# A change to a kernel

A Trainium2 kernel in raw Bass. Each change is traced through the code before it is run; then its result is given, and at the end why.

## The inputs

From the reference program:

~~~python
D_MODEL = 1024
BATCH = 1
SEQ = 256
DEPTH = 1
SB_HEADS = 8
SB_HEAD_DIM = 64
MLA_HEADS = 8
QK_NOPE_DIM = 64
QK_ROPE_DIM = 32
V_HEAD_DIM = 64
Q_LORA_RANK = 256
KV_LORA_RANK = 128
SB_WIDTH = SB_HEADS * SB_HEAD_DIM
MLA_WIDTH = MLA_HEADS * V_HEAD_DIM
D_MIX = SB_WIDTH + MLA_WIDTH
IN_COLS = 3 * SB_WIDTH + Q_LORA_RANK + KV_LORA_RANK + QK_ROPE_DIM
D_FF = 2816
CONV_WIDTH = 3
PLE_DIM = 256
Q_BLOCK = 128
ROPE_THETA = 10000.0
NORM_EPS = 1e-6
MAX_POS_OFFSET = 4096
CHUNK = 64
D_MIX_2 = D_MODEL
C_CONV = D_MIX_2 // 4
CONV_WIDTH_2 = 31
N_HEADS = 8
HEAD_DIM = 64
D_ATT = N_HEADS * HEAD_DIM
D_Q_LAT = 256
D_KV_LAT = 128
IDX_HEADS = 8
IDX_DIM = 64
TOPK_MAX = 256
C_POOL = D_MIX_2 // 4
POOL_WINDOWS = (2, 4, 8, 16)
POOL_GROUP = C_POOL // 4
N_GROUPS = 4
EXPERTS_PER_GROUP = 8
N_EXPERTS = N_GROUPS * EXPERTS_PER_GROUP
D_EXPERT = 512
MOE_BLOCK = 128
EPS = 1e-6
IN_SPLITS = (C_CONV, C_CONV, D_Q_LAT, D_KV_LAT, IDX_HEADS * IDX_DIM, IDX_DIM, IDX_HEADS, C_POOL)
def setup_inputs(seed=0):
    out = dict(first_inputs(seed))
    for name, value in second_inputs(seed + 1).items():
        if name != "x":
            out[name + "_2"] = value
    return out
def setup_inputs(seed=0):
    import zlib
    import numpy as np
    out = dict(_drawn_inputs(seed))
    spreads = {}
    factors = {'conv_b': 6.183,
     'g_ple_gate': 5.526,
     'b_ple_gate': 8.0,
     'norm1_g_2': 8.0,
     'conv_b_2': 52.749,
     'conv_ln_g_2': 8.0,
     'conv_ln_b_2': 50.986,
     'q_norm_g_2': 8.0,
     'kv_norm_g_2': 8.0,
     'w_uq_2': 3.159,
     'w_uk_2': 3.061,
     'pool_scale_2': 5.623,
     'norm2_g_2': 5.33,
     'router_g_b_2': 8.0,
     'router_e_b_2': 8.0}
    for name, (base, spread) in spreads.items():
        noise = np.random.default_rng([zlib.crc32(name.encode()), seed]).standard_normal(out[name].shape)
        drawn = base * np.exp(spread * noise) if base else spread * noise
        out[name] = __import__('jax').numpy.asarray(drawn.astype(out[name].dtype))
    for name, factor in factors.items():
        out[name] = (out[name] * factor).astype(out[name].dtype)
    return out
~~~

## The kernel

This version passes the check below. Parts that the changes do not touch are left out, as marked.

~~~python
import math
import itertools
import concourse.bass as bass
from concourse import mybir
from contextlib import ExitStack
import numpy as np
F32 = mybir.dt.float32
F32R = mybir.dt.float32r
I32 = mybir.dt.int32
ALU = mybir.AluOpType
ACT = mybir.ActivationFunctionType
AX = mybir.AxisListType
S = 256
# ... lines 14 to 16 left out
SLOT = 4096
EPS = 1e-6
BIG = 1e30
GONE = -3.4e38
OUTSIDE = -3.0e38
MAGIC = 12582912.0
C1 = 6.28125
# ... lines 24 to 30 stand in the diff
]
COL = {}
NCOLS = 0
# ... lines 34 to 40 stand in the diff
    CON[_n] = (NCON, _c)
    NCON += _c
STREAM = ([("win", 1), ("win", 3), ("win", 2), ("wqkv", 0)] + [("modw", j) for j in range(7)] + [("wo", 0), ("wo", 1), ("wup", 0), ("modw", 7)]
          + [("wup", j) for j in range(1, 11)] + [("wdown", j) for j in range(6)] + [("wple", 0), ("wgate", 0), ("wgate", 1)]
          + [("modw", j) for j in range(8, 12)] + [("win2", j) for j in range(4)] + [("wsm2", 0), ("wout2", 0), ("wout2", 1)]
          + [("exps", j) for j in (0, 1, 2, 4, 5, 10, 11, 12, 13, 14, 15, 16)] + [("exps", j) for j in range(19, 96)])
PLACE = dict(zip(STREAM, itertools.chain((1, 2, 3, 4, 5), itertools.cycle((0, 1, 2, 3, 6, 4, 5)))))
BEFORE = {x: y for i, x in enumerate(STREAM) for y in [z for z in STREAM[:i] if PLACE[z] == PLACE[x]][-1:]}
# ... lines 49 to 59 left out
    def then_inc(self, signal, *key):
        signal.value += signal.step
        signal.at[key[0] if len(key) == 1 else key] = signal.value
        if self.ins is not None:
            self.ins.then_inc(signal.sem, signal.step)
        return (signal.sem, signal.value)
# ... lines 66 to 69 left out
    def wait_ge(self, *marks):
        for mark in marks:
            if mark is None:
                continue
            sem, value = mark
            if value > self.passed.get(id(sem), 0):
                self.passed[id(sem)] = value
                if self.e is not None:
                    self.e.wait_ge(sem, value)
    def matmul(self, o, l, r, start, stop):
        return Issue(self.e and self.e.matmul(o, l, r, start=start, stop=stop, skip_group_check=True))
# ... lines 81 to 92 left out
    def tensor_scalar(self, o, a, s1, s2, op0, op1=None):
        if op1 is None:
            return Issue(self.e and self.e.tensor_scalar(o, a, s1, None, op0))
        return Issue(self.e and self.e.tensor_scalar(o, a, s1, s2, op0, op1))
# ... lines 97 to 100 left out
    def memset(self, o, v):
        return Issue(self.e and self.e.memset(o, v))
# ... lines 103 to 111 left out
    def dma_start(self, o, i):
        return Issue(self.e and self.e.dma_start(o, i))
def build(nc, A, out):
    with ExitStack() as ctx:
        def sb(name, shape, dt=F32):
            return ctx.enter_context(nc.sbuf_tensor(name, shape, dt))
        def sem(name):
            return ctx.enter_context(nc.semaphore(name))
        with nc.sbuf_tensor("ring_front", [128, 6 * SLOT], F32):
# ... lines 121 to 127 stand in the diff
        sq = sb("sq", [128, 2048])
        yT = sb("yT", [128, 2048])
        with nc.sbuf_tensor("fr", [128, 17408], F32R) as fr:
            pass
        ar = sb("ar", [128, 17408])
        cols = sb("cols", [128, NCOLS])
        con = sb("con", [128, NCON])
        flag = sb("flag", [128, 1], I32)
        rb = sb("rb", [128, 2, S])
        sd = sb("sd", [128, 2, S])
        misc = sb("misc", [128, 304])
        ps = ctx.enter_context(nc.psum_tensor("ps", [128, 8, 512], F32))
        made = {}
        def signals(name):
            made[name] = tuple(Signal(sem(f"{e}_{name}")) for e in ("pe", "act", "dve", "pool"))
            return made[name]
        pe_in, act_in, dve_in, pool_in = signals("in")
        pe_stick, act_stick, dve_stick, pool_stick = signals("stick")
        pe_lat, act_lat, dve_lat, pool_lat = signals("lat")
# ... lines 147 to 154 left out
        pe_conv, act_conv, dve_conv, pool_conv = signals("conv")
        pe_out2, act_out2, dve_out2, pool_out2 = signals("out2")
        pe_route, act_route, dve_route, pool_route = signals("route")
        pe_exp, act_exp, dve_exp, pool_exp = signals("exp")
# ... lines 159 to 165 stand in the diff
        over_in = [Signal(sem(f"over_ring{i}"), 16) for i in range(RING)]
        over_stored = Signal(sem("over_stored"), 16)
        def slot(name, j):
            i = PLACE[name, j]
            return ring[:, i * SLOT:(i + 1) * SLOT]
        def loaded(name, j, half=0):
            return ring_in[PLACE[name, j]][name, j, half]
        def col(name, k=0, n=1):
            o = COL[name][0] + k
            return cols[:, o:o + n]
# ... lines 176 to 178 left out
        def tile(buf, k, o=0):
            return buf[:, o + k * S:o + (k + 1) * S]
        def bank(b, lo=0, hi=512):
            return ps[:, b, lo:hi]
        def half(b, m):
            return ps[:, b, m * S:m * S + S]
# ... lines 185 to 194 left out
        ident, ntri, ones = cn("ident"), cn("ntri"), cn("ones")
# ... lines 196 to 198 left out
        qm, km, vm = 7680, 9728, 11776
# ... lines 200 to 202 left out
        oT, lat = hT, yT
        pos_i = ar[:, 15360:15360 + S].bitcast(I32)
        rx0 = ar[:, rxo:rxo + S]
        x_hi, x_lo = fr[:, qm:qm + 2048], fr_r[:, 0:2048]
        cm = yT[:, 1536:1920]
        cmv = by(cm, 128)[:, 0:3:2, :]
        rcol, silu_c, mod, small = misc[:, 4:6], misc[:, 8:16], misc[:, 256:304], misc[:, 16:48]
        R, R2, RS = slice(64, 96), slice(64, 128), slice(96, 128)
        OB = (6, 7)
        part_place = [fr[:, vm:vm + 1024], fr_r[:, 2048:3072], fr_r[:, 3072:4096], fr[:, wT:wT + 1024], fr[:, vS:vS + 1024],
                      fr[:, 15360:16384]]
# ... lines 214 to 220 stand in the diff
            return slot("win", j)[:, step * k:step * k + n], buf[:, 0:n], buf[:, 512:512 + n]
        OX, OW = (0, 2048), [4096, 5120] + [7680 + 1024 * k for k in range(6)]
        WO_ORDER = [(0, 0), (0, 1), (0, 2), (0, 3), (1, 0), (1, 1), (1, 2), (1, 3)] + [(n, k) for n in range(2) for k in range(4, 8)]
        def wo_part(n, k):
# ... lines 225 to 229 left out
        partial, fac, mt, dg = misc[:, 56:60], misc[:, 72:78], yT, rb[:, 0, :]
# ... lines 231 to 238 left out
        DOWN_ORDER = [(f, n) for f in range(20) for n in range(2)] + [(f, n) for n in range(2) for f in (20, 21)]
        def down_src(f, n):
            return slot("wdown", f // 4)[:, (f % 4) * 1024 + 512 * n:(f % 4) * 1024 + 512 * n + 512]
        pT, eT, brow = 0, 512, 2560
# ... lines 243 to 270 left out
        sums = ar[:, 768:1024]
# ... lines 272 to 301 left out
        rco = CON["rcount"][0]
# ... lines 303 to 332 left out
        def tensor(pe):
# ... lines 334 to 344 left out
            def mod_slot(j, *free):
                b = 4 if j // 4 else 5
                pe.wait_ge(loaded("modw", j), pool_mod["cond", j // 8], *free)
# ... lines 348 to 353 left out
            def mod_total(s, *free):
                pe.wait_ge(dve_mod["sum", s], *free)
                for c in range(4):
                    t = pe.matmul(ps[:, 5, 4 * c:4 * c + 4], ar[:, modp + 128 * c:modp + 128 * c + 128], ident[:, 0:128:32], True, True)
                t.then_inc(pe_mod, "total", s)
# ... lines 359 to 364 stand in the diff
                    t = pe.matmul(half(4 + m // 2, m % 2), ring[:, 512 * k + 128 * m:512 * k + 128 * m + 128], tile(hT, k),
                                  k == 0 and m % 2 == 0, k == 7)
# ... lines 367 to 374 stand in the diff
                    pe.wait_ge(act_in["hi", "k", k], dve_in["x_lo", k])
                    for p in range(3):
                        if p == 2:
                            pe.wait_ge(dve_in["lo", "k", k])
                        for m in group:
# ... lines 380 to 385 stand in the diff
                        t = pe.matmul(ps[:, 1, j:j + 1], rx0[:, 128 * j:128 * j + 128], ones[:, 0:1], True, True)
                    t.then_inc(pe_in, "rcol")
            def stick_scores(i, *free):
                b = 2 * (i % 2)
                pe.wait_ge(dve_in["q", i // 2], dve_in["k", i // 2], *free)
                for par in range(2):
                    rows = slice(64 * par, 64 * par + 64)
# ... lines 393 to 396 left out
            def stick_weights(i):
# ... lines 398 to 405 left out
                t.then_inc(pe_stick, "sums", i)
# ... lines 407 to 414 left out
            stick_scores(0, act_in["root"], dve_in["rcol"])
            stick_scores(1)
            pe.wait_ge(dve_in["q", 1])
            for k in range(8):
                _, wh, wl = part("lat", k)
                pe.wait_ge(act_lat["hi", "lat", k])
# ... lines 421 to 434 stand in the diff
                _, wh, wl = part("v", k)
                pe.wait_ge(act_lat["hi", "v", k])
                if k == 0:
                    pe.wait_ge(dve_lat["kr"], dve_in["k", 1])
                for p in range(3):
                    if p == 2:
                        pe.wait_ge(dve_lat["lo", "v", k])
                    for j in range(2):
                        x = (x_lo if p == 1 else x_hi)[:, S * k + 128 * j:S * k + 128 * j + 128]
                        t = pe.matmul(bank(7 - j), x, wl if p == 2 else wh, k == 0 and p == 0, k == 7 and p == 2)
                        if p == 2 and k == 7:
                            t.then_inc(pe_lat, "v7", j)
                if k < 7:
                    t.then_inc(pe_lat, "v", k)
                if k == 3:
# ... lines 450 to 452 left out
                    t.then_inc(pe_lat, "norm", 0)
                    pe.wait_ge(act_lat["sq", 1])
                    pe.matmul(half(5, 0), ones, tile(sq, 0, 1024), True, True).then_inc(pe_lat, "norm", 1)
# ... lines 456 to 460 left out
            for i in range(4):
                b = (4, 5, OB[1], OB[0])[i]
                pe.wait_ge(loaded("wqkv", 0), *((act_lat["root", 0], act_lat["root", 1]), (), (act_lat["v", 0],), (act_stick["o", 0],))[i])
# ... lines 464 to 468 left out
                t.then_inc(pe_lat, "qm", i)
# ... lines 470 to 472 left out
            for i in range(4):
                b = 4 + i % 2
                pe.wait_ge(dve_lat["kvn"], *(((act_lat["qm", i], dve_lat["qm", i]) if i < 2 else (act_lat["km", i - 2],))))
                pe.matmul(half(b, 0), slot("wqkv", 0)[:, KVU + 128 * i:KVU + 128 * i + 128], ar[:, kvn:kvn + S],
                          True, True).then_inc(pe_lat, "km", i)
            for j in range(2):
                pe.wait_ge(act_lat["km", 2 + j])
                pe.matmul(bank(4 + j), ar[:, kvn + 128 * j:kvn + 128 * j + 128], slot("wqkv", 0)[:, KVU + 512:KVU + 1024],
                          True, True).then_inc(pe_lat, "vm", j)
# ... lines 482 to 490 left out
            def mla_scores(i):
                pe.wait_ge(act_lat["qm", 3], dve_lat["qm", 3], act_lat["km", 3], pool_lat["kr"],
# ... lines 493 to 533 left out
            def out_products(j, n, ks):
                o = bank(2 * j + n)
                for k in ks:
                    _, wh, wl = wo_part(n, k)
# ... lines 538 to 577 left out
            for j in range(11):
                for k in range(8):
                    wh, wl = weight_place(8 * j + k)
# ... lines 581 to 593 left out
            def down(f, j, n):
                wh, wl = weight_place(DOWN_ORDER.index((f, n)))
# ... lines 596 to 618 left out
            def gate(j, n, k):
                _, wh, wl = gate_part(n, k)
# ... lines 621 to 864 left out
            for g in range(GROUPS):
                x0 = 1024 * (g % 2)
# ... lines 867 to 920 left out
            for i in range(5):
                lo, n = (256 * i, 256) if i < 3 else (768 + 128 * (i - 3), 128)
                pe.wait_ge(loaded("exps", 12 * END + 8 + i) if i < 3 else landed[f"half{i - 3}"]["all"],
                           dve_end["y", i - 2] if i > 1 else None)
                b = 2 + i % 2
                for k in range(4):
                    for q in range(4):
                        o = last_place(i) + column_place(i, q, k)
                        t = pe.matmul(ps[32 * q:32 * q + 32, b, 0:n], ar[:, aT + 128 * k + 32 * q:aT + 128 * k + 32 * q + 32],
                                      ring[:, o:o + n], k == 0, k == 3)
# ... lines 931 to 936 left out
                              False, True).then_inc(pe_end, "sum", j, i)
        def scalar(act):
            def row_root(o, i, dim):
# ... lines 940 to 946 stand in the diff
                act.activation(sq[:, 1024 * i:1024 * i + 1024], xT[:, 1024 * i:1024 * i + 1024], ACT.Square).then_inc(act_in, "sq", i)
                for k in range(4 * i, 4 * i + 4):
                    act.wait_ge(dve_in["h", k])
                    act.copy(tile(x_hi, k), tile(hT, k)).then_inc(act_in, "x_hi", k)
            act.wait_ge(landed["cols"]["all"])
            act.activation(silu_c, col("c", 0, 8), ACT.Silu).then_inc(act_mod, "silu")
            for k in range(6):
                if k == 5:
                    act.wait_ge(dve_in["pos"])
                rounded("k", k, act_in)
            act.wait_ge(pe_in["sums"])
            act.copy(sd[:, 0, :], half(0, 0)).then_inc(act_in, "sums")
            act.wait_ge(pe_in["total"], dve_in["eps"])
            row_root(sd[:, 0, :], half(0, 1), 32 * 1024).then_inc(act_in, "root")
            for i, dst in enumerate((sinT, cosT)):
                act.wait_ge(dve_in["angle", i])
                act.activation(ar[R2, dst:dst + S], ar[R2, dst:dst + S], ACT.Sin).then_inc(act_in, "table", i)
            act.tables("natural_log_exp_and_others")
            for k in range(6, 8):
                act.wait_ge(pe_in["k", k - 6, 0])
                rounded("k", k, act_in)
            for k in range(6):
                act.wait_ge(pe_in["k", k + 2, 0 if k < 5 else 2])
                rounded("lat", k, act_lat)
            def stick_logs(i):
# ... lines 972 to 976 left out
                act.wait_ge(t, pe_stick["sums", i - 2] if i > 1 else None)
                act.activation(l, a, ACT.Ln, bias=1.0).then_inc(act_stick, "ln", i)
            def stick_exp(i):
                act.wait_ge(pe_stick["sums", i], pe_stick["values", i - 2] if i > 1 else None)
# ... lines 981 to 988 left out
            for k in range(6, 8):
                act.wait_ge(pe_lat["lat", k - 6])
                rounded("lat", k, act_lat)
            for k in range(5):
                act.wait_ge(pe_lat["lat", k + 2])
                rounded("v", k, act_lat)
            act.wait_ge(dve_lat["lat"])
            act.activation(sq[:, 0:512], lat[:, 0:512], ACT.Square).then_inc(act_lat, "sq", 0)
            act.wait_ge(dve_lat["kvlat"])
            act.activation(sq[:, 1024:1280], lat[:, 512:768], ACT.Square).then_inc(act_lat, "sq", 1)
            stick_exp(0)
            stick_exp(1)
            for k in range(5, 8):
                act.wait_ge(pe_lat["v", k - 5])
                rounded("v", k, act_lat)
            for i, dim in enumerate((256, 128)):
                act.wait_ge(pe_lat["norm", i])
                row_root(sd[:, i, :], half(4 + i, 0), dim).then_inc(act_lat, "root", i)
            act.wait_ge(pe_lat["v7", 1], dve_in["rcol"])
# ... lines 1008 to 1012 left out
            def query_top(i):
                act.wait_ge(pe_lat["qm", i])
# ... lines 1015 to 1039 left out
            def out_rounded(n, k):
                src, hi, _ = wo_part(n, k)
# ... lines 1042 to 1048 left out
                act.copy(tile(fr, k, OX[0]), tile(hT, k)).then_inc(act_wo, "x_hi", k)
# ... lines 1050 to 1124 left out
                act.copy(tile(fr, k, XH), tile(yT, k)).then_inc(act_up, "x_hi", k)
# ... lines 1126 to 1165 left out
            def gate_rounded(n, k):
                src, hi, _ = gate_part(n, k)
# ... lines 1168 to 1266 left out
            def dsa_out(p):
                act.wait_ge(pe_soft["dsa", "values", 2 * p + 1], dve_conv["ckv"])
                act.copy(yT[:, 512 + 512 * p:1024 + 512 * p], bank(OB[p])).then_inc(act_out2, "at", p)
            shares("dsa", 0, dsa_s[0], 0.125)
            act.wait_ge(pe_out2["pool", 1])
            for c in range(2):
                act.copy(tile(yT, 6 + c), half(5, c), col("pool_scale", c)).then_inc(act_out2, "pool", c)
# ... lines 1274 to 1283 left out
            for k in range(8):
                act.wait_ge(dve_out2["x", k], pe_out2["squares", k - 4] if k > 3 else None)
                act.activation(tile(sq, k % 4), tile(xT, k), ACT.Square).then_inc(act_out2, "xsq", k)
            act.wait_ge(pe_out2["squares", 7], act_out2["at", 1], pool_conv["pm"], pool_conv["rwg"])
            act.copy(sums, half(ST, 0)).then_inc(act_route, "sums")
            act.wait_ge(pe_route["cols"])
            row_root(misc[:, 112:114], ps[:, ST, S:S + 2], 32 * 1024).then_inc(act_route, "root")
            act.wait_ge(dve_route["rh"], pe_out2["logits", 7])
            for n in (0, 2, 1, 3):
                act.wait_ge(pe_route["tokens", n])
                act.copy(yT[:, 512 * n:512 * n + 512], bank(TOKB[n]), misc[:, 114 + n // 2:115 + n // 2]).then_inc(act_route, "h", n)
# ... lines 1295 to 1331 left out
            act.wait_ge(dve_end["total"])
# ... lines 1333 to 1336 left out
                act.copy(o, o, whole[:, 4 + j:5 + j]).then_inc(act_end, "out", j)
        def vector(dve):
            def rest(signal, name, k, ready):
                src, hi, lo = part(name, k)
# ... lines 1341 to 1351 stand in the diff
            pf, kk = ar[R2, rt:rt + S], ar[R2, rt + S:rt + 2 * S]
            dve.wait_ge(landed["pos"]["all"])
            t = dve.tensor_copy(pf, pos_i[R2, :]).then_inc(dve_in, "pos")
            dve.wait_ge(t, landed["con"]["all"])
            t = dve.tensor_scalar(pf, pf, con[R2, CON["freq"][0]:CON["freq"][0] + 1], None, ALU.mult).then_inc(dve_in, "freq")
            for i, (add, dst) in enumerate(((0.0, sinT), (0.25, cosT))):
                o = ar[R2, dst:dst + S]
                dve.wait_ge(t)
                t = dve.tensor_scalar(kk, pf, 1.0 / (2 * math.pi), add, ALU.mult, ALU.add).then_inc(dve_in, "turns", i)
                dve.wait_ge(t)
                t = dve.tensor_scalar(kk, kk, MAGIC, MAGIC, ALU.add, ALU.subtract).then_inc(dve_in, "whole", i)
                dve.wait_ge(t)
                t = dve.scalar_tensor_tensor(o, kk, -C1, pf, ALU.mult, ALU.add).then_inc(dve_in, "less1", i)
                dve.wait_ge(t)
                t = dve.scalar_tensor_tensor(o, kk, -C2, o, ALU.mult, ALU.add).then_inc(dve_in, "less2", i)
                dve.wait_ge(t)
                t = dve.scalar_tensor_tensor(o, kk, -C3, o, ALU.mult, ALU.add).then_inc(dve_in, "less3", i)
                dve.wait_ge(t)
                t = dve.tensor_scalar(o, o, add * 2 * math.pi, 3.1415925, ALU.add, ALU.min).then_inc(dve_in, "below", i)
                dve.wait_ge(t)
                t = dve.tensor_scalar(o, o, -3.1415925, None, ALU.max).then_inc(dve_in, "angle", i)
            for k in range(6):
                rest(dve_in, "k", k, act_in["hi", "k", k])
            dve.wait_ge(act_in["root"])
            dve.reciprocal(rx0, sd[:, 0, :]).then_inc(dve_in, "rx")
            dve.wait_ge(pe_in["q", 7], dve_in["rx"])
            for j in range(2):
                o = ar[:, qT + 512 * j:qT + 512 * j + 512]
                dve.scalar_tensor_tensor(by(o, S), by(bank(4 + j), S), 0.125, wide(rx0, 2), ALU.mult, ALU.mult).then_inc(dve_in, "q", j)
            o = ar[R2, sinT:sinT + S]
            dve.wait_ge(act_in["table", 0])
            dve.tensor_scalar(o, o, con[R2, CON["sign"][0]:CON["sign"][0] + 1], None, ALU.mult).then_inc(dve_in, "sin")
# ... lines 1384 to 1387 left out
            dve.wait_ge(pe_in["rcol"])
            dve.tensor_scalar(rcol, ps[:, 1, 0:2], 1.0 / 128, None, ALU.mult).then_inc(dve_in, "rcol")
            for k in range(3, 5):
                rest(dve_lat, "lat", k, act_lat["hi", "lat", k])
            for j in range(2):
                o = ar[:, kT + 512 * j:kT + 512 * (j + 1)]
                dve.wait_ge(pe_in["k", 7, 2 * j])
                dve.tensor_tensor(by(o, S), by(bank(6 + j), S), wide(rx0, 2), ALU.mult).then_inc(dve_in, "k", j)
# ... lines 1396 to 1403 left out
            for k in range(6, 8):
                rest(dve_lat, "lat", k, act_lat["hi", "lat", k])
            for k in range(5):
                rest(dve_lat, "v", k, act_lat["hi", "v", k])
            dve.wait_ge(pe_lat["lat", 7])
            t = dve.tensor_tensor(by(lat[:, 0:512], S), by(bank(4), S), wide(rx0, 2), ALU.mult).then_inc(dve_lat, "lat")
# ... lines 1410 to 1416 stand in the diff
            t = dve.tensor_tensor(kr, kr, kr2, ALU.add).then_inc(dve_lat, "kr_sum")
            dve.wait_ge(t)
            dve.tensor_tensor(kr, kr, rx0[R, :], ALU.mult).then_inc(dve_lat, "kr_norm")
            for k in range(5, 8):
                rest(dve_lat, "v", k, act_lat["hi", "v", k])
            for i in range(2):
                dve.wait_ge(act_lat["root", i])
                dve.reciprocal(rb[:, i, :], sd[:, i, :]).then_inc(dve_lat, "r", i)
            dve.wait_ge(dve_lat["r", 0], landed["cols"]["all"])
            for k in range(2):
                dve.scalar_tensor_tensor(tile(ar, k, qn), tile(lat, k), col("g_q_lat", k), rb[:, 0, :], ALU.mult, ALU.mult).then_inc(dve_lat, "qn", k)
            dve.wait_ge(dve_lat["r", 1])
            dve.scalar_tensor_tensor(ar[:, kvn:kvn + S], lat[:, 512:768], col("g_kv_lat"), rb[:, 1, :], ALU.mult, ALU.mult).then_inc(dve_lat, "kvn")
# ... lines 1430 to 1432 left out
            x2 = by(ar[R, o:o + 512], S)
            cb = ar[R, cosT:cosT + S].rearrange("p (o t) -> p o t", o=1).broadcast_to([32, 2, S])
            sb_ = ar[RS, sinT:sinT + S].rearrange("p (o t) -> p o t", o=1).broadcast_to([32, 2, S])
            for i in range(4):
                b = (4, 5, OB[1], OB[0])[i]
                x1 = by(ar[R, qm + 512 * i:qm + 512 * i + 512], S)
                dve.wait_ge(pe_lat["qm", i])
                dve.tensor_tensor(x1, by(ps[R, b, :], S), cb, ALU.mult).then_inc(dve_lat, "q_cos", i)
                dve.wait_ge(dve_lat["qm", i - 1] if i else None)
                t = dve.tensor_tensor(x2, by(ps[RS, b, :], S), sb_, ALU.mult).then_inc(dve_lat, "q_sin", i)
                dve.wait_ge(t)
                dve.tensor_tensor(x1, x1, x2, ALU.add).then_inc(dve_lat, "qm", i)
            for j in range(2):
                dve.wait_ge(pe_lat["vm", j])
                dve.tensor_copy(ar[:, vm + 512 * j:vm + 512 * j + 512], bank(4 + j)).then_inc(dve_lat, "vm", j)
# ... lines 1448 to 1465 left out
            def mod_sum(s):
                dve.wait_ge(pe_mod["slot", 4 * s + 3], pe_mod["total", s - 1] if s else None)
                dve.tensor_copy(ar[:, modp:modp + 512], bank(4 if s else 5)).then_inc(dve_mod, "sum", s)
            def mod_total(s):
                turned = ps[:, 5, 0:16].rearrange("p (c q) -> p q c", q=4)
                o, mb = (x.rearrange("p (q c) -> p q c", c=4) for x in (mod[:, 16 * s:16 * s + 16], col("mod_b", 16 * s, 16)))
                dve.wait_ge(pe_mod["total", s])
# ... lines 1473 to 1477 left out
            def out_input(k):
                hi, lo = (tile(fr, k, o) for o in OX)
                dve.wait_ge(act_wo["x_hi", k])
                dve.tensor_tensor(lo, tile(hT, k), hi.bitcast(F32), ALU.subtract).then_inc(dve_wo, "x_lo", k)
            def group_factor(g):
                dve.wait_ge(act_wo["root", g])
                dve.reciprocal(rb[:, g, :], sd[:, g, :]).then_inc(dve_wo, "r", g)
            def group_norm(k):
                g = k // 4
                dve.wait_ge(dve_wo["r", g], act_stick["osq", 1] if g == 0 else act_wo["osq", 1])
                dve.scalar_tensor_tensor(tile(hT, k), tile(hT, k), col("g_grp", k), rb[:, g, :], ALU.mult, ALU.mult).then_inc(dve_wo, "norm", k)
# ... lines 1489 to 1553 left out
                    dve.scalar_tensor_tensor(tile(yT, k), tile(xT, k), col("g_pre_ffn", k), half(3, 0), ALU.mult, ALU.mult).then_inc(dve_up, "h", k)
# ... lines 1555 to 1730 left out
            dve.tensor_scalar(low, cn("iota"), -1000.0, None, ALU.add).then_inc(dve_route, "low")
# ... lines 1732 to 1808 left out
        def gpsimd(pool):
# ... lines 1810 to 1828 left out
            t = pool.tensor_copy(ar[R, km:km + 2048].rearrange("p (h t) -> p h t", t=S),
                                 ar[R, rt:rt + S].rearrange("p (o t) -> p o t", o=1).broadcast_to([32, 8, S])).then_inc(pool_lat, "kr")
# ... lines 1831 to 1868 left out
            t = pool.tensor_tensor(ut, ones, ntri, ALU.add).then_inc(pool_conv, "ut")
# ... lines 1870 to 1875 left out
            pool.wait_ge(t, loaded("wsm2", 0))
# ... lines 1877 to 1885 left out
            pool.wait_ge(t)
            t = pool.tensor_tensor(q8[:, :, 16:272], q4[:, :, 16:272], q4[:, :, 12:268], ALU.add).then_inc(pool_conv, "p8")
            pool.wait_ge(t)
# ... lines 1889 to 1895 stand in the diff
            pool.wait_ge(t)
            t = pool.tensor_tensor(pmv, pmv, puv[:, :, 16:272], ALU.subtract).then_inc(pool_conv, "pm")
            pool.wait_ge(t, dve_conv["gc"], dve_in2["glu"])
# ... lines 1899 to 1905 left out
        def used(name, j, half=1):
            if name == "exps":
                return (pe_exp["slot", j, half] if j % 12 < 8 else pe_exp["slot", j],)
            if name == "wup":
                return (pe_up[j, 7],)
            if name == "wdown":
                return (pe_down[4 * j + 3, 1] if j < 5 else pe_down[21, 1, 1],)
# ... lines 1913 to 1938 stand in the diff
                if (name, j) == ("modw", 1):
                    sp.wait_ge(pe_in["q", 7])
                elif (name, j) in BEFORE:
                    sp.wait_ge(*used(*BEFORE[name, j]))
                sp.dma_start(slot(name, j)[:, 0:n], A[name][j][:, 0:n]).then_inc(ring_in[PLACE[name, j]], name, j, 0)
            def more_load(j, name, *free):
                lo = 0
                sp.wait_ge(*free)
                for o in more[j]:
                    n = o.shape[1]
                    sp.dma_start(o, A["exps"][j][:, lo:lo + n]).then_inc(landed[name], "all")
                    lo += n
            for name, j in STREAM[:-1]:
                if (name, j) == ("wple", 0):
                    sp.wait_ge(pe_up[10, 7])
# ... lines 1954 to 1959 stand in the diff
                    more_load(7, "more7", pe_out2["pool", 1], pe_out2["rbias"], pe_soft["dsa", "values", 3], act_out2["at", 0], act_out2["at", 1],
                              dve_conv["tap", 30], pool_conv["pm"], pool_conv["rwg"], dve_out2["rbias"], act_out2["pool", 1])
                    for i in (8, 9, 6):
                        more_load(i, f"more{i}")
                elif (name, j) == ("exps", 16):
                    for i in (17, 18):
                        more_load(i, f"again{i}", *used("exps", i - 9))
            j = 12 * END + 11
            sp.wait_ge(*used(*BEFORE["exps", j]))
            for n in range(2):
                o = last_place(3 + n)
                sp.dma_start(ring[:, o:o + 2048], A["exps"][j][:, 2048 * n:2048 * n + 2048]).then_inc(landed[f"half{n}"], "all")
            for j in range(2):
                sp.wait_ge(act_end["out", j], dve_end["out", j])
                sp.dma_start(out[:, 1024 * j:1024 * j + 1024], sq[:, 1024 * j:1024 * j + 1024]).then_inc(stored, "out", j)
# ... lines 1975 to 1988 left out
        def over_sync(sp):
            for ex in range(NE):
                for s in range(12):
                    n = 12 * ex + s
                    sp.wait_ge(over_pe[("slot",) + divmod(n - RING, 12)] if n >= RING else None)
                    o = SLOT * (n % RING)
                    sp.dma_start(ring[:, o:o + SLOT], A["exps"][12 * (ex // 4) + s]).then_inc(over_in[n % RING], ex, s)
            for j in range(2):
                sp.wait_ge(over_dve["out", j, 0], over_dve["out", j, 1])
                sp.dma_start(out[:, 1024 * j:1024 * j + 1024], sq[:, 1024 * j:1024 * j + 1024]).then_inc(over_stored, "all")
        def over_tensor(pe):
# ... lines 2000 to 2008 left out
            for ex in range(NE):
                q = ex % 4
                pe.wait_ge(over_dve["row", ex], over_act["x", 3], over_dve["act", ex - 1, 3] if ex else None)
                pe.matmul(bank(3, 0, S), ones[0:32, :], over_row(ex), True, True).then_inc(over_pe, "wide", ex)
# ... lines 2013 to 2123 left out
        def _(e):
# ... lines 2125 to 2129 left out
        def _(e):
# ... lines 2131 to 2134 left out
        def _(e):
# ... lines 2136 to 2139 left out
        def _(e):
# ... lines 2141 to 2144 left out
        def _(e):
            gpsimd(Program(e))
def _feat(a):
    t, k = a.shape
    return np.ascontiguousarray(a.T.reshape(k // 128, 128, t).transpose(1, 0, 2).reshape(128, -1))
# ... lines 2150 to 2152 left out
def _slots(parts):
    out = np.zeros((len(parts), 128, SLOT), np.float32)
    for i, w in enumerate(parts):
        x = _rows(w).reshape(128, -1)
        out[i, :, :x.shape[1]] = x
    return out
def lay_out(I):
    L = {k: np.asarray(v) for k, v in I.items()}
    for k in L:
# ... lines 2162 to 2175 stand in the diff
        "g_post_ffn": c128(L["g_post_ffn"]), "g_ple_gate": c128(L["g_ple_gate"]), "b_ple_gate": c128(L["b_ple_gate"]),
        "g_post_ple": c128(L["g_post_ple"]), "c": c128(L["c_2"][0]), "mod_b": c128(L["mod_b_2"]),
        "norm1_g": c128(L["norm1_g_2"]),
        "conv_k2": np.concatenate([L["conv_k_2"][:, 128 * c:128 * c + 128].T for c in range(2)], 1),
        "conv_b2": c128(L["conv_b_2"]), "ln_g": c128(L["conv_ln_g_2"]), "ln_b": c128(L["conv_ln_b_2"]),
        "q_norm": c128(L["q_norm_g_2"]), "kv_norm": c128(L["kv_norm_g_2"]), "pool_scale": c128(L["pool_scale_2"]),
# ... lines 2182 to 2187 stand in the diff
    inv = (1.0 / (np.float64(10000.0) ** (np.arange(0, 32, 2) / 32.0))).astype(np.float32)
    n = np.arange(1, S + 1)
    rc = np.zeros((128, 512), np.float32)
    for c in range(2):
        for half in range(2):
            rc[64 * half:64 * half + 64, S * c:S * c + S] = 1.0 / np.minimum(n, (2, 4, 8, 16)[2 * c + half])
    consts = {
        "ident": np.eye(128), "ntri": -(j[:, None] >= j[None, :]).astype(np.float32), "ones": np.ones((128, 128)),
        "rcount": rc, "freq": inv[j % 16][:, None], "sign": np.where(j % 32 < 16, -1.0, 1.0)[:, None],
# ... lines 2197 to 2200 left out
    kr = w[:, 1920:1952]
# ... lines 2202 to 2258 left out
~~~

## The check

Each version is built for the chip and then run in the instruction-level simulator with its race detector on. The run must end, and the outputs must be finite and agree with the reference within bounds. A version can fail by a data race, a semaphore race, a deadlock, NaN or inf, wrong values, a read of memory that it has not written, or a refusal by the build. The simulator fills memory that was never written with NaN and refuses most reads of bytes that still belong to an earlier tile.

## Change 1, to the kernel above

~~~diff
--- before.py
+++ after.py
@@ -24,7 +24,7 @@
 C2 = float(np.float32(round((2 * math.pi - 6.28125) * 2 ** 21) / 2 ** 21))
 C3 = 2 * math.pi - C1 - C2
 COLS = [
-    ("g_pre_mix", 8), ("g_q_lat", 2), ("g_kv_lat", 1), ("g_grp", 8), ("g_post_mix", 8), ("g_pre_ffn", 8),
+    ("g_q_lat", 2), ("g_kv_lat", 1), ("g_grp", 8), ("g_post_mix", 8), ("g_pre_ffn", 8),
     ("conv_w", 132), ("conv_b", 44), ("g_post_ffn", 8), ("g_ple_gate", 8), ("b_ple_gate", 8), ("g_post_ple", 8),
     ("c", 8), ("mod_b", 48), ("norm1_g", 8), ("conv_k2", 62), ("conv_b2", 2), ("ln_g", 2), ("ln_b", 2),
     ("q_norm", 2), ("kv_norm", 1), ("pool_scale", 2), ("norm2_g", 8), ("final_g", 8), ("router_b", 36),
@@ -34,7 +34,7 @@
 for _n, _c in COLS:
     COL[_n] = (NCOLS, _c)
     NCOLS += _c
-CONSTS = [("ident", 128), ("ntri", 128), ("ones", 128), ("rcount", 512), ("freq", 1), ("sign", 1), ("rev", 16), ("iota", 32)]
+CONSTS = [("ident", 128), ("ntri", 128), ("ones", 128), ("freq", 1), ("sign", 1), ("rev", 16), ("iota", 32), ("rcount", 512)]
 CON = {}
 NCON = 0
 for _n, _c in CONSTS:
@@ -121,7 +121,8 @@
             with nc.sbuf_tensor("fr_r", [128, SLOT], F32R) as fr_r:
                 pass
         ring = sb("ring", [128, RING * SLOT])
-        xT = sb("xT", [128, 2048])
+        xg = sb("xg", [128, 8 + 2048])
+        g_pre_mix, xT = xg[:, 0:8], xg[:, 8:2056]
         with nc.sbuf_tensor("fr_h", [128, 2048], F32R) as fr_h:
             pass
         hT = sb("hT", [128, 2048])
@@ -159,7 +160,7 @@
         pe_end, act_end, dve_end, pool_end = signals("end")
         ring_in = [Signal(sem(f"ring{i}_in"), 16) for i in range(RING)]
         landed = {n: Signal(sem(f"{n}_in"), 16) for n in (
-            ["g", "x0", "x2", "x4", "w0", "w1", "w2", "w4", "w6", "cols", "con", "pos", "p", "brow"]
+            ["x0", "x2", "x4", "w0", "w1", "w2", "w4", "w6", "cols", "con", "rcount", "pos", "p", "brow"]
             + ["more3", "more6", "more7", "more8", "more9", "again17", "again18", "half0", "half1"])}
         stored = Signal(sem("stored"), 16)
         over_pe, over_act, over_dve = (Signal(sem(f"over_{e}")) for e in ("pe", "act", "dve"))
@@ -214,7 +215,7 @@
         part_at = {("k", k): (0, 1, 2, 3, 4, 5, 0, 1)[k] for k in range(8)}
         part_at.update({("lat", k): (2, 3, 4, 5, 0, 1, 2, 3)[k] for k in range(8)})
         part_at.update({("v", k): (4, 5, 0, 1, 2, 4, 5, 0)[k] for k in range(8)})
-        part_src = {"k": (1, 512, 512), "lat": (3, 448, 384), "v": (2, 512, 512)}
+        part_src = {"k": (1, 512, 512), "lat": (3, 448, 448), "v": (2, 512, 512)}
         def part(name, k):
             j, step, n = part_src[name]
             buf = part_place[part_at[name, k]]
@@ -359,6 +360,9 @@
             def three_products(o, wh, wl, xh, xl, p, start, stop):
                 pe_l, pe_r = (wl if p == 2 else wh), (xl if p == 1 else xh)
                 return pe.matmul(o, pe_l, pe_r, start, stop)
+            pe.wait_ge(dve_in["zeros"])
+            for _ in range(5):
+                pe.matmul(half(7, 0), yT[:, 0:128], yT[:, 0:256], True, True)
             for k in range(8):
                 pe.wait_ge(landed[("w0", "w1", "w2", "w2", "w4", "w4", "w6", "w6")[k]]["all"], dve_in["h", k])
                 for m in range(4):
@@ -367,8 +371,6 @@
                 t.then_inc(pe_in, "q", k)
             pe.wait_ge(landed["con"]["all"])
             column_sums(0, [(tile(sq, k), act_in["sq", k // 4]) for k in range(8)]).then_inc(pe_in, "sums")
-            pe.wait_ge(act_in["sums"])
-            pe.matmul(half(0, 1), ones, sd[:, 0, :], True, True).then_inc(pe_in, "total")
             for k in range(8):
                 _, wh, wl = part("k", k)
                 for group in ([range(4)] if k < 7 else [range(2), range(2, 4)]):
@@ -380,6 +382,9 @@
                             t = three_products(half(6 + m // 2, m % 2), wh[:, 128 * m:128 * m + 128], wl[:, 128 * m:128 * m + 128],
                                                tile(x_hi, k), tile(x_lo, k), p, k == 0 and p == 0 and m % 2 == 0, k == 7 and p == 2)
                     t.then_inc(pe_in, "k", k, group[0])
+                if k == 0:
+                    pe.wait_ge(act_in["sums"])
+                    pe.matmul(half(0, 1), ones, sd[:, 0, :], True, True).then_inc(pe_in, "total")
                 if k == 4:
                     pe.wait_ge(dve_in["rx"])
                     for j in range(2):
@@ -421,14 +426,12 @@
                 for p in range(3):
                     if p == 2:
                         pe.wait_ge(dve_lat["lo", "lat", k])
-                    for m, o in enumerate((half(4, 0), half(4, 1), half(5, 0))):
-                        t = three_products(o, wh[:, 128 * m:128 * m + 128], wl[:, 128 * m:128 * m + 128], tile(x_hi, k), tile(x_lo, k), p,
-                                           k == 0 and p == 0 and m % 2 == 0, k == 7 and p == 2)
+                    for m, o in enumerate((half(4, 0), half(4, 1), half(5, 0), half(6, 0))):
+                        c = slice(320, 448) if m == 3 else slice(128 * m, 128 * m + 128)
+                        pe.wait_ge(dve_in["k", 0])
+                        t = three_products(o, wh[:, c], wl[:, c], tile(x_hi, k), tile(x_lo, k), p,
+                                           k == 0 and p == 0 and m != 1, k == 7 and p == 2)
                 t.then_inc(pe_lat, "lat", k)
-            pe.wait_ge(loaded("win", 3), dve_in["k", 0])
-            for k in range(8):
-                t = pe.matmul(ps[R2, 6, 0:S], slot("win", 3)[:, 448 * k + 384:448 * k + 448], tile(hT, k), k == 0, k == 7)
-            t.then_inc(pe_lat, "kr")
             stick_weights(0)
             stick_weights(1)
             for k in range(8):
@@ -940,7 +943,7 @@
                 return act.activation(o, i, ACT.Sqrt, bias=eps, scale=1.0 / dim)
             def rounded(name, k, signal):
                 src, hi, _ = part(name, k)
-                act.wait_ge(loaded("win", part_src[name][0]))
+                act.wait_ge(loaded("win", part_src[name][0], k // 4 if name == "k" else 0))
                 act.copy(hi, src).then_inc(signal, "hi", name, k)
             for i in range(2):
                 act.wait_ge(*((landed["x0"]["all"], landed["x2"]["all"]) if i == 0 else (landed["x4"]["all"],)))
@@ -1341,11 +1344,11 @@
                 dve.wait_ge(ready)
                 dve.tensor_tensor(lo, src, hi.bitcast(F32), ALU.subtract).then_inc(signal, "lo", name, k)
             dve.memset(misc[:, 0:1], EPS).then_inc(dve_in, "eps")
-            dve.wait_ge(landed["g"]["all"])
+            dve.memset(yT[:, 0:256], 0.0).then_inc(dve_in, "zeros")
             for i in range(2):
                 for k in range(4 * i, 4 * i + 4):
                     dve.wait_ge(landed[("x0", "x0", "x2", "x2", "x4", "x4", "x4", "x4")[k]]["all"])
-                    dve.tensor_scalar(tile(hT, k), tile(xT, k), col("g_pre_mix", k), None, ALU.mult).then_inc(dve_in, "h", k)
+                    dve.tensor_scalar(tile(hT, k), tile(xT, k), g_pre_mix[:, k:k + 1], None, ALU.mult).then_inc(dve_in, "h", k)
                 for k in range(4 * i, 4 * i + 4):
                     dve.wait_ge(act_in["x_hi", k])
                     dve.tensor_tensor(tile(x_lo, k), tile(hT, k), tile(x_hi, k).bitcast(F32), ALU.subtract).then_inc(dve_in, "x_lo", k)
@@ -1410,7 +1413,7 @@
             dve.wait_ge(t)
             dve.tensor_tensor(lat[:, 512:768], half(5, 0), rx0, ALU.mult).then_inc(dve_lat, "kvlat")
             kr, kr2 = ar[R, rt:rt + S], ar[R, rt + S:rt + 2 * S]
-            dve.wait_ge(pe_lat["kr"], act_in["table", 1], dve_in["sin"])
+            dve.wait_ge(pe_lat["lat", 7], act_in["table", 1], dve_in["sin"])
             dve.tensor_tensor(kr, ps[R, 6, 0:S], ar[R, cosT:cosT + S], ALU.mult).then_inc(dve_lat, "kr_cos")
             t = dve.tensor_tensor(kr2, ps[RS, 6, 0:S], ar[RS, sinT:sinT + S], ALU.mult).then_inc(dve_lat, "kr")
             dve.wait_ge(t)
@@ -1889,7 +1892,7 @@
             t = pool.tensor_tensor(pview(p16, 1)[:, :, 16:272], q8[:, :, 16:272], q8[:, :, 8:264], ALU.add).then_inc(pool_conv, "p16")
             for lo, src, c in ((0, p2, 0), (64, p4, 0), (0, p8, 1), (64, p16, 1)):
                 o = CON["rcount"][0] + S * c
-                pool.wait_ge(t, landed["con"]["all"])
+                pool.wait_ge(t, landed["rcount"]["all"])
                 t = pool.tensor_tensor(ar[lo:lo + 64, pmx + S * c:pmx + S * c + S], ar[lo:lo + 64, src + 16:src + 272],
                                        con[lo:lo + 64, o:o + S], ALU.mult).then_inc(pool_conv, "mean", c)
             pmv = by(ar[:, pmx:pmx + 512], S)
@@ -1913,26 +1916,27 @@
             if name == "modw":
                 return (pe_mod["slot", j],)
             return {
-                ("win", 1): (pe_in["k", 7, 2],), ("win", 3): (pe_lat["kr"],), ("win", 2): (pe_lat["v7", 1],), ("wqkv", 0): (pe_lat["vm", 1],),
+                ("win", 1): (pe_in["k", 7, 2],), ("win", 3): (pe_lat["lat", 7],), ("win", 2): (pe_lat["v7", 1],), ("wqkv", 0): (pe_lat["vm", 1],),
                 ("wo", 0): (dve_wo["lo", 0, 7], pool_wo["lo", 0, 2]), ("wo", 1): (dve_wo["lo", 1, 6], pool_wo["lo", 1, 7]),
                 ("wple", 0): (pe_gate["e", 1, 1],), ("wgate", 0): (pool_gate["lo", 0, 7],),
                 ("wgate", 1): (dve_gate["lo", 1, 6], pool_gate["lo", 1, 7]), ("win2", 0): (pe_in2["glu"],), ("win2", 1): (pe_in2["qi", 1],),
                 ("win2", 2): (pe_conv["ckv"],), ("win2", 3): (pe_conv["pool"],), ("wsm2", 0): (pe_conv["vd", 1], pool_conv["rw"]),
                 ("wout2", 0): (pe_out2["tile", 3],), ("wout2", 1): (pe_out2["tile", 7],)}[name, j]
         def sync(sp):
-            for n, o, i in (("g", cols[:, 0:8], A["cols"][:, 0:8]), ("x0", xT[:, 0:512], A["xT"][:, 0:512]),
+            for n, o, i in (("x0", xg[:, 0:520], A["xg"][:, 0:520]),
                             ("w0", ring[:, 0:512], A["win"][0][:, 0:512]), ("w1", ring[:, 512:1024], A["win"][0][:, 512:1024]),
-                            ("x2", xT[:, 512:1024], A["xT"][:, 512:1024]), ("w2", ring[:, 1024:2048], A["win"][0][:, 1024:2048]),
-                            ("x4", xT[:, 1024:2048], A["xT"][:, 1024:2048]), ("w4", ring[:, 2048:3072], A["win"][0][:, 2048:3072]),
-                            ("w6", ring[:, 3072:4096], A["win"][0][:, 3072:4096]), ("cols", cols[:, 8:NCOLS], A["cols"][:, 8:NCOLS]),
-                            ("con", con[:, :], A["con"]), ("pos", pos_i, A["pos"])):
+                            ("x2", xg[:, 520:1032], A["xg"][:, 520:1032]), ("w2", ring[:, 1024:2048], A["win"][0][:, 1024:2048]),
+                            ("x4", xg[:, 1032:2056], A["xg"][:, 1032:2056]), ("w4", ring[:, 2048:3072], A["win"][0][:, 2048:3072]),
+                            ("w6", ring[:, 3072:4096], A["win"][0][:, 3072:4096]), ("cols", cols[:, :], A["cols"]),
+                            ("con", con[:, 0:rco], A["con"][:, 0:rco]), ("pos", pos_i, A["pos"])):
                 sp.dma_start(o, i).then_inc(landed[n], "all")
             def ring_load(name, j):
                 n = {("win", 3): 3584, ("wqkv", 0): 3072, ("wdown", 5): 2048, ("wple", 0): 2048, ("win2", 3): 2048,
                      ("wsm2", 0): 3104}.get((name, j), SLOT)
-                if name == "exps" and j in (12, 13):
+                if (name, j) in (("win", 1), ("exps", 12), ("exps", 13)):
                     for h in range(2):
-                        sp.wait_ge(*used(*BEFORE[name, j], h))
+                        if name == "exps":
+                            sp.wait_ge(*used(*BEFORE[name, j], h))
                         sp.dma_start(slot(name, j)[:, 2048 * h:2048 * h + 2048],
                                      A[name][j][:, 2048 * h:2048 * h + 2048]).then_inc(ring_in[PLACE[name, j]], name, j, h)
                     return
@@ -1954,6 +1958,8 @@
                     sp.dma_start(ar[:, pT:pT + 512], A["pT"]).then_inc(landed["p"], "all")
                     sp.dma_start(ar[:, brow:brow + 1024], A["brow"]).then_inc(landed["brow"], "all")
                 ring_load(name, j)
+                if (name, j) == ("wqkv", 0):
+                    sp.dma_start(con[:, rco:rco + 512], A["con"][:, rco:rco + 512]).then_inc(landed["rcount"], "all")
                 if (name, j) == ("exps", 4):
                     more_load(3, "more3", pe_conv["qu", 1], dve_in2["glu"])
                 elif (name, j) == ("exps", 5):
@@ -2162,14 +2168,13 @@
         if L[k].ndim > 1 and L[k].shape[0] == 1 and k not in ("x", "p", "positions", "c_2"):
             L[k] = L[k][0]
     A = {}
-    A["xT"] = _feat(L["x"][0])
     A["pT"] = _feat(L["p"][0, 0])
     A["brow"] = np.ascontiguousarray(np.broadcast_to(L["b_ple_gate"].reshape(1, 1024), (128, 1024)))
     A["pos"] = np.ascontiguousarray(np.broadcast_to(L["positions"].astype(np.int32).reshape(1, S), (128, S)))
     def c128(v):
         return v.reshape(-1, 128).T
     parts = {
-        "g_pre_mix": c128(L["g_pre_mix"]), "g_q_lat": c128(L["g_q_lat"]), "g_kv_lat": c128(L["g_kv_lat"]),
+        "g_q_lat": c128(L["g_q_lat"]), "g_kv_lat": c128(L["g_kv_lat"]),
         "g_grp": np.concatenate([c128(L["g_grp_sb"]), c128(L["g_grp_mla"])], 1),
         "g_post_mix": c128(L["g_post_mix"]), "g_pre_ffn": c128(L["g_pre_ffn"]),
         "conv_w": np.concatenate([c128(L["conv_w"][i]) for i in range(3)], 1), "conv_b": c128(L["conv_b"]),
@@ -2182,6 +2187,7 @@
         "norm2_g": c128(L["norm2_g_2"]), "final_g": c128(L["final_g_2"]),
         "router_b": np.broadcast_to(np.concatenate([L["router_g_b_2"], L["router_e_b_2"].reshape(-1)])[None], (128, 36)),
     }
+    A["xg"] = np.ascontiguousarray(np.concatenate([c128(L["g_pre_mix"]), _feat(L["x"][0])], 1))
     A["cols"] = np.ascontiguousarray(np.concatenate([parts[n] for n, _ in COLS], 1))
     assert A["cols"].shape == (128, NCOLS)
     j = np.arange(128)
~~~

### Trace

1. The hunks in order.
- COLS loses g_pre_mix (8 columns).
- CONSTS moves rcount to the end.
- xg [128, 2056] replaces xT; g_pre_mix and xT become slices of it.
- landed loses "g" and gains "rcount".
- part_src "lat" goes from 384 to 448 columns.
- Five PE matmuls on yT zeros go into half(7,0).
- "total" moves inside the k loop, after k = 0.
- The separate kr matmuls leave; a fourth product m = 3 goes to half(6,0).
- rounded takes a half index for win 1.
- DVE gains a memset of yT[:, 0:256].
- The DVE kr wait and the win 3 free mark become pe_lat["lat", 7]; Pool waits landed["rcount"].
- The first SP loads are recut, win 1 loads in two halves, and rcount loads after wqkv.
- lay_out builds A["xg"].

2. Is every column of xg loaded before its reader? The cuts are 0:520, 520:1032 and 1032:2056, which in xT are 0:512, 512:1024 and 1024:2048, plus g in 0:8. DVE waits landed "x0" before `g_pre_mix[:, k:k + 1]` at k = 0, and both g and tiles 0 and 1 come with x0. At k = 2 it waits x2, at k = 4 x4. ACT's Square for i = 0 waits x0 and x2. A["xg"] concatenates 8 and 2048 columns, so host and chip agree. xT is now a slice that is sliced again, as rx0 already is in `rx0[:, 128 * j:...]`. xg grows 32 bytes per partition and cols shrinks 32.

3. cols is loaded whole under landed["cols"], which the printed readers (silu_c, g_q_lat) await. `parts` loses the same entry as COLS, so the assert on NCOLS holds. Whether a left-out line still names g_pre_mix is not printed.

4. For con, rco = 3*128 + 1 + 1 + 16 + 32 = 434. The first load covers 0:434 (ident, ntri, ones, freq, sign, rev, iota), the later one 434:946, which is all of NCON. Pool's mean loop reads con at CON["rcount"][0] after landed["rcount"], and that DMA is issued with no wait after wqkv. The concatenation of consts is left out.

5. Warm-up matmuls: who writes their operands? DVE's `memset(yT[:, 0:256], 0.0)` posts "zeros" with no earlier DMA wait, and PE waits it. Both operands are fp32 SBUF, output 128 x 256 in bank 7. That area is next written by k products with m = 2, start True at k = 0, p = 0; PE matmuls complete in order per the Trainium skill's TensorE page, and the start clears the bank's bits and overwrites. The next printed writer of yT[:, 0:256] is DVE's lat, after pe_lat["lat", 7], a later PE matmul. Zero operands are finite.

6. Does moving "total" close a cycle? PE k = 0 needs hi k 0, x_lo 0 and lo k 0. PE then waits act_in["sums"]; ACT reaches that copy after rounding k = 0 to 5, which uses six separate places and no PE free, plus dve "pos" and pe "sums" (already issued). ACT then waits "total" and posts "root". DVE waits root only after its rest for k = 0 to 5. PE k = 1 to 4 needs only those; at k = 4 it waits "rx", after root. ACT rounds k = 6 after pe_in["k", 0, 0], posted before total. No cycle. In bank 0 the total's start clears bits, while half(0,0)'s data was already copied, since act "sums" is the wait in front. sd is written by that copy.

7. lat at 448: src is win 3 at 448*k for 448 columns, end 3584, exactly the load. hi uses 0:448, lo 512:960 of a 1024-wide place. m = 3 takes columns 320:448, so column 384 lands on partition 64, where kr read it before; 96 follows for RS. Partitions 0 to 63 hold unused numbers. Start flags at k = 0, p = 0: m = 0 clears bank 4, m = 1 does not, m = 2 clears bank 5, m = 3 clears bank 6. All three banks accumulate over 24 products, as the flags fall once each.

8. Is bank 6 free at the first m = 3? It held k products 0 and 1, read by DVE as dve_in["k", 0], and PE waits that mark. Could this wait deadlock? stick_scores(0) already waits dve_in["k", 0] ahead of the lat loop, and DVE reaches it after lat k = 3 and 4 roundings, which need only pe_in["k", 5] and ["k", 6]. It closes there. DVE reading bank 7 for k 1 is a different bank.

9. After lat, DVE's kr waits pe_lat["lat", 7], whose increment is on m = 3 itself, the last product. v's first write to bank 6 comes after `pe.wait_ge(dve_lat["kr"], dve_in["k", 1])`. Between them only stick_weights run, as before, on lines left out. win 3's slot is reread by modw 3 after ["lat", 7]: PE waited lo lat 7 at p = 2, so ACT and DVE reads are finished. No printed wait still uses pe_lat["kr"].

10. The win 1 halves: `ring_in[PLACE[name, j]], name, j, h` posts 16 for columns 0:2048 and 32 for 2048:4096. k = 0 to 3 occupy 0:2048, k = 4 to 7 the rest, so k//4 names the right half; DVE's rest follows ACT's hi. Is the wait of 16 met by the first DMA alone? The two are issued back to back, with no wait between. The Trainium skill's DMA page warns that two DMAs in flight on one semaphore can fill a count from the second's engines, so on hardware value 16 does not prove that half 0 landed. Whether the check sees this depends on how it models two DMAs of one queue.

11. On that question, ring_load already posts exps 12 and 13 by halves under separate keys on one ring semaphore, with SP's only intervening wait being a free mark of the old slot, not the landing of half 0. The loaded() helper takes a half, which suggests readers wait per half, but those reader lines are left out. Against it, x0, x2, half0 and half1 each have their own semaphore. The doubt remains open; if it fails, the failure is a semaphore race at ACT's first rounded("k", 0). win 1 has no BEFORE entry, so skipping the free wait for it is right.

12. Weighing: values, addresses, PSUM flags and wait order all close. The riskiest new access is m = 3 into bank 6, closed by `pe.wait_ge(dve_in["k", 0])` and, at the far end, by v's wait on dve_lat["kr"]. The remaining danger is the shared ring_in[1] with two loads in flight. The printed code's own split loads make tolerance by the check somewhat likelier than refusal, so the forecast is a pass, with a semaphore race as the runner-up.

Verdict before the run: it passes the check (chance of passing: 63 in 100).

### Result

The version failed with a semaphore race.

~~~text
SemaphoreRace: Activation (I-11148) waits for semaphore $165 ring1_in >= 16, which can be met by SP (I-63) (incremented it to 16) and also by SP (I-64) (incremented it to 32): on hardware the wait may pass after either.
~~~

## Trying a fix

Step 10 found it: I-63 and I-64 are the two `("win", 1)` halves, taking `ring1_in` to 16 and 32, and I-11148 is ACT's wait for 16. The second half needs its own semaphore; making SP wait for the first would hold up every later load.

~~~diff
--- before.py
+++ after.py
@@ -161,5 +161,5 @@
         ring_in = [Signal(sem(f"ring{i}_in"), 16) for i in range(RING)]
         landed = {n: Signal(sem(f"{n}_in"), 16) for n in (
-            ["x0", "x2", "x4", "w0", "w1", "w2", "w4", "w6", "cols", "con", "rcount", "pos", "p", "brow"]
+            ["x0", "x2", "x4", "w0", "w1", "w2", "w4", "w6", "win1", "cols", "con", "rcount", "pos", "p", "brow"]
             + ["more3", "more6", "more7", "more8", "more9", "again17", "again18", "half0", "half1"])}
         stored = Signal(sem("stored"), 16)
@@ -171,5 +171,6 @@
             return ring[:, i * SLOT:(i + 1) * SLOT]
         def loaded(name, j, half=0):
-            return ring_in[PLACE[name, j]][name, j, half]
+            signal = landed["win1"] if (name, j, half) == ("win", 1, 1) else ring_in[PLACE[name, j]]
+            return signal[name, j, half]
         def col(name, k=0, n=1):
             o = COL[name][0] + k
@@ -1939,5 +1940,6 @@
                             sp.wait_ge(*used(*BEFORE[name, j], h))
                         sp.dma_start(slot(name, j)[:, 2048 * h:2048 * h + 2048],
-                                     A[name][j][:, 2048 * h:2048 * h + 2048]).then_inc(ring_in[PLACE[name, j]], name, j, h)
+                                     A[name][j][:, 2048 * h:2048 * h + 2048]).then_inc(
+                                         landed["win1"] if (name, h) == ("win", 1) else ring_in[PLACE[name, j]], name, j, h)
                     return
                 if (name, j) == ("modw", 1):
~~~

Only the first half now raises `ring1_in` to 16, and only the second raises `win1_in`. The next load of place 1 waits for `pe_in["k", 7, 2]`, which follows all of ACT's waits on the old slot, so its increment to 32 is ordered. One more semaphore is needed, which should fit. Left-out uses of `rco` or `g_pre_mix`, and the new bank 6 products, could still hide a second fault. Chance of passing: 77 in 100.

The patched version passed the check.

The run confirms that giving columns 2048:4096 of `("win", 1)` the mark `landed["win1"]` removes the race; the patched version was not run on a chip. It cures the fault: a count of 16 on `ring1_in` now comes from the first half alone, and no wait is added on SP, so both halves may still be in flight together. It gives up one more semaphore. The second fault that the forecast feared did not show.

## Why change 1 failed

For a wait for at least a count, an increment that it does not count is safe when it is ordered after the wait, or after the increments that the wait counted. The second half's was ordered after neither. The Trainium skill's DMA page supplies the reason: a DMA's 16 comes from engines that finish independently, and one queue does not order two completions.

Before the change a single DMA brought the whole of win 1, and the next load of that place, modw 2, waits `pe_in["k", 7, 2]`. A chip could be harmed too: ACT's copy and DVE's subtraction could read columns of half 0 that had not landed. That harm was not run.

The trace in hindsight. Step 10 traced the right pair and cited the right rule, then left the verdict to how the check "models two DMAs of one queue". The rule that it cited already answers this for the chip, and the check lists a semaphore race as a failure.

Step 11 then leaned on exps 12 and 13. That split is not the same: it has `sp.wait_ge(*used(*BEFORE[name, j], h))` before each half, while the new branch has `if name == "exps":` around it, so win 1 has no wait at all between its two DMAs. Whether that wait alone protects exps is not settled by the printed lines, since its readers are left out. The better comparison was step 11's own: x0, x2, half0 and half1 each have a semaphore, and the patched version gives the second half of win 1 one as well.

Step 12 said that "wait order" closes, which is false for ACT's wait for 16, and turned the exps split into "tolerance by the check somewhat likelier than refusal", an argument from passing code. The waited value 16 against a reachable 32 with no order between was enough to forecast the race.

To carry over. When two DMAs raise one semaphore and a wait counts only the first, check that something holds the second DMA back until the first has landed or the wait on its count has passed; otherwise the intermediate count proves nothing. A similar split elsewhere counts as precedent only if its waits are the same.
